# A change to a kernel

A Trainium2 kernel in Tile for eight cores. Each change is traced through the code before it is run; then its result is given, and at the end why.

## The inputs

From the reference program:

~~~python
D_MODEL = 1024
BATCH = 1
SEQ = 1024
DEPTH = 1
GDN_HEADS = 8
GDN_DK = 128
GDN_DV = 128
GDN_CONV = 4
GDN_CHUNK = 64
MLA_HEADS = 8
MLA_Q_RANK = 384
MLA_KV_RANK = 256
MLA_NOPE = 128
MLA_ROPE = 64
MLA_V = 128
ROPE_THETA = 10000.0
Q_BLOCK = 128
D_FF = 2816
FFN_CONV = 3
EPS = 1e-6
SPLIT_SIZES = (
    3 * GDN_HEADS * GDN_DK if GDN_DK == GDN_DV else 2 * GDN_HEADS * GDN_DK + GDN_HEADS * GDN_DV,
    GDN_HEADS * GDN_DV,
    GDN_HEADS,
    GDN_HEADS,
    MLA_Q_RANK,
    MLA_KV_RANK,
    MLA_ROPE,
    D_MODEL,
    D_MODEL,
)
D_IN = sum(SPLIT_SIZES)
kernel_name = "hybrid_gdn_mla_convffn_block"
_drawn_inputs = setup_float32
def setup_float32(seed: int = 0) -> dict:
    key = jax.random.key(0)
    ks = jax.random.split(key, 24)
    L, D = DEPTH, D_MODEL
    nrm = lambda k, shape, fan: jax.random.normal(k, shape, jnp.float32) * (fan ** -0.5)
    gain = lambda k, n: 1.0 + 0.05 * jax.random.normal(k, (L, n), jnp.float32)
    a_log = jnp.log(jax.random.uniform(ks[3], (L, GDN_HEADS), jnp.float32, 1.0, 16.0))
    dt = jnp.exp(jax.random.uniform(ks[4], (L, GDN_HEADS), jnp.float32, math.log(1e-3), math.log(1e-1)))
    dt_bias = dt + jnp.log(-jnp.expm1(-dt))
    return {
        "x": jax.random.normal(ks[0], (BATCH, SEQ, D), jnp.float32),
        "norm_mix_g": gain(ks[1], D),
        "w_in": nrm(ks[2], (L, D, D_IN), D),
        "conv_qkv_w": nrm(ks[5], (L, GDN_CONV, SPLIT_SIZES[0]), GDN_CONV),
        "gdn_a_log": a_log,
        "gdn_dt_bias": dt_bias,
        "gdn_norm_g": gain(ks[6], GDN_DV),
        "mla_q_norm_g": gain(ks[7], MLA_Q_RANK),
        "w_uq": nrm(ks[8], (L, MLA_Q_RANK, MLA_HEADS * (MLA_NOPE + MLA_ROPE)), MLA_Q_RANK),
        "mla_kv_norm_g": gain(ks[9], MLA_KV_RANK),
        "w_ukv": nrm(ks[10], (L, MLA_KV_RANK, MLA_HEADS * (MLA_NOPE + MLA_V)), MLA_KV_RANK),
        "w_o_gdn": nrm(ks[11], (L, GDN_HEADS * GDN_DV, D), GDN_HEADS * GDN_DV),
        "w_o_mla": nrm(ks[12], (L, MLA_HEADS * MLA_V, D), MLA_HEADS * MLA_V),
        "w_out": nrm(ks[13], (L, D, D), D),
        "norm_ffn_g": gain(ks[14], D),
        "w_up": nrm(ks[15], (L, D, 2 * D_FF), D),
        "conv_ffn_w": nrm(ks[16], (L, FFN_CONV, 2 * D_FF), FFN_CONV),
        "w_down": nrm(ks[17], (L, D_FF, D), D_FF),
        "norm_final_g": 1.0 + 0.05 * jax.random.normal(ks[18], (D,), jnp.float32),
    }
def setup_float32(seed=0):
    import zlib
    import numpy as np
    out = dict(_drawn_inputs(seed))
    spreads = {}
    factors = {'gdn_norm_g': 14.728, 'mla_q_norm_g': 8.0, 'mla_kv_norm_g': 8.0, 'norm_ffn_g': 5.809}
    for name, (base, spread) in spreads.items():
        noise = np.random.default_rng([zlib.crc32(name.encode()), seed]).standard_normal(out[name].shape)
        drawn = base * np.exp(spread * noise) if base else spread * noise
        out[name] = __import__('jax').numpy.asarray(drawn.astype(out[name].dtype))
    for name, factor in factors.items():
        out[name] = (out[name] * factor).astype(out[name].dtype)
    return out
def setup_inputs():
    return {k: jnp.asarray(v).astype(jnp.bfloat16) for k, v in setup_float32(0).items()}
~~~

## The kernel

This version passes the check below. Parts that the changes do not touch are left out, as marked.

~~~python
from contextlib import ExitStack
import numpy as np
import ml_dtypes
from concourse import mybir
import concourse.bass as bass
BF = mybir.dt.bfloat16
F = mybir.dt.float32
H = mybir.dt.float16
A = mybir.AluOpType
ACT = mybir.ActivationFunctionType
AX = mybir.AxisListType
GROUPS = [list(range(8))]
ALL = ("core_a", "core_b", "hbm")
NEG = -1.0e30
def input_shard_spec():
    return {
        "w_uq": (None, None, ALL),
        "w_ukv": (None, None, ALL),
        "gdn_a_log": (None, ALL),
        "gdn_dt_bias": (None, ALL),
    }
def _tables():
    p = np.arange(128)
    J, I = p[:, None], p[None, :]
    ident = (J == I).astype(np.float32)
# ... lines 26 to 41 left out
def kernel(tc, ins, outs):
# ... lines 43 to 51 left out
    SC = float((128 + 64) ** -0.5)
    with tc.sbuf_pool(name="cst", bufs=1) as C, tc.sbuf_pool(name="ring", bufs=6) as WR, \
# ... lines 54 to 57 left out
        E = phase0.enter_context(tc.sbuf_pool(name="early", bufs=1))
        phase = ExitStack()
        PX = phase.enter_context(tc.sbuf_pool(name="phx", bufs=1))
        phase1 = ExitStack()
        P1 = phase1.enter_context(tc.sbuf_pool(name="pha", bufs=1))
        def xs(name, dt=BF):
            return PX.tile([128, 1024], dt, name=name, tag="xs", bufs=9)
        def psa(dt=F):
            return PA.tile([128, 1024], dt, name="psa", tag="psa")
        def psb(dt=F):
            n = 512 if dt == F else 1024
            return PB.tile([128, n], dt, name="psb", tag="psb")
        def bc(ap, n):
            return ap.unsqueeze(2).to_broadcast([ap.shape[0], ap.shape[1], n])
        def bm(ap, n):
            return ap.unsqueeze(1).to_broadcast([ap.shape[0], n, ap.shape[1]])
        def v3(ap, n=128):
            return ap.rearrange("p (a b) -> p a b", b=n)
        def nosync(inst, other):
            tc.add_manual_dep(inst.ins, other.ins.name, mybir.DependencyInfo(
                mybir.DependencyClass.NoSync, mybir.DependencyReason.DATA), reason="issue order")
        def sync_on(inst, other):
            tc.add_manual_dep(inst.ins, other.ins.name, mybir.DependencyInfo(
                mybir.DependencyClass.Sync, mybir.DependencyReason.DATA), reason="after")
        nc.scalar.preload_act_table_set("natural_log_exp_and_others")
        cb = C.tile([128, cb_np.shape[1]], BF, name="cb")
        NR = 8 + 8 + 3 + 2 + 1 + 12
        rowp = C.tile([NR, 128], BF, name="rowp")
        rowf = C.tile([6, 3, 128], BF, name="rowf")
        nc.gpsimd.memset(rowf[:], 0.0)
        hd = C.tile([128, 2], BF, name="hd")
        xo = W.tile([128, 1024], BF, name="xo")
        xt = [xs("x%d" % t) for t in range(8)]
        rtab = C.tile([128, 64], F, name="rtab")
        tri = C.tile([128, 128], F, name="tri")
        nc.sync.dma_start(out=xo[:], in_=x[bass.ds(pid * 128, 128), :])
        nc.scalar.dma_start(out=cb[:, 0:128], in_=cb_d[:, 0:128])
        for a0, a1, nm, eng in ((0, 8, "norm_mix_g", nc.scalar), (8, 16, "norm_ffn_g", nc.gpsimd), (16, 19, "mla_q_norm_g", nc.gpsimd),
                                (19, 21, "mla_kv_norm_g", nc.gpsimd), (21, 22, "gdn_norm_g", nc.gpsimd)):
            eng.dma_start(out=rowp[a0:a1, :], in_=ins[nm][0].rearrange("(k p) -> k p", p=128))
        for c in range(3):
            nc.scalar.dma_start(out=rowp[22 + 4 * c:26 + 4 * c, :],
# ... lines 100 to 104 left out
        wq = P1.tile([128, 4, 8, 128], BF, name="wq")
        nc.sync.dma_start(out=wq[:, 1], in_=w_in[:, bass.ds(pid * 128 + 1024, 128)].rearrange("(k p) c -> p k c", p=128))
        wct = PX.tile([128, 8, 768], BF, name="wct", tag="wcs", bufs=1)
        wc = wct[:, :, 0:720]
        def sdma(**kw):
            late_dmas.append(nc.sync.dma_start(**kw))
            if len(late_dmas) > 1:
                nosync(late_dmas[-1], late_dmas[-2])
        wab = C.tile([128, 8, 16], BF, name="wab")
        sdma(out=wab[:], in_=w_in[:, 4096:4112].rearrange("(k p) c -> p k c", p=128))
# ... lines 115 to 122 left out
        wuq = W.tile([128, 3, 192], BF, name="wuq")
        sdma(out=wuq[:], in_=ins["w_uq"][0].rearrange("(k p) c -> p k c", p=128))
        wukv = W.tile([128, 2, 256], BF, name="wukv")
# ... lines 126 to 131 left out
        def ring(name):
            return WR.tile([128, 4, 1024], BF, name=name, tag="ring")
        def ring2(name, src):
            hs = []
            for i in range(2):
                t_ = ring(name + str(i))
                ringdma[name + str(i)] = nc.sync.dma_start(out=t_[:], in_=src[i * 512:(i + 1) * 512, :].rearrange("(k p) c -> p k c", p=128))
                hs.append(t_)
            return lambda k, c0, c1: hs[k // 4][:, k % 4, c0:c1]
        w_br = [None, None]
        w_br[0] = ring2("wbr0", w_in[:, 4816:4816 + 1024])
        for i in range(2):
            nosync(ringdma["wbr0%d" % i], late_dmas[-1])
        w_oa = ring2("w_o_gdn", ins["w_o_gdn"][0])
        w_ob = ring2("w_o_mla", ins["w_o_mla"][0])
        w_ou = ring2("w_out", ins["w_out"][0])
        ident = cb[:, 0:128]
        identh = C.tile([128, 128], H, name="identh")
        late_dve.append(nc.vector.tensor_copy(identh[:], ident))
        mask_u = cb[:, 128:256]
        mask_q = cb[:, 256:384]
        lev = [cb[:, 384 + l * 128:512 + l * 128] for l in range(7)]
        rope = cb[:, 384 + 896:384 + 896 + 1024]
        onesb = C.tile([128, 128], BF, name="onesb")
        nc.gpsimd.memset(onesb[:], 1.0)
        onesh = C.tile([128, 128], H, name="onesh")
        nc.gpsimd.memset(onesh[:], 1.0)
        onesf = C.tile([128, 128], F, name="onesf")
        nc.gpsimd.memset(onesf[:], 1.0)
        cst = C.tile([128, 4], F, name="cst")
        nc.gpsimd.memset(cst[:, 0:1], 1e-6)
        nc.gpsimd.memset(cst[:, 1:2], 4e-6)
        nc.gpsimd.memset(cst[:, 2:3], 5.12e-10)
        lnops = []
        def newton(out, in_, scale, eps):
            sh = list(in_.shape)
            v = SM.tile(sh, F, name="nv", tag="nv%d" % sh[-1])
            y = SM.tile(sh, F, name="ny", tag="ny%d" % sh[-1])
            t = SM.tile(sh, F, name="nt", tag="nt%d" % sh[-1])
            nc.vector.tensor_scalar(v[:], in_, scale, eps, A.mult, A.add)
            nc.vector.tensor_scalar(y[:].bitcast(mybir.dt.int32), v[:].bitcast(mybir.dt.int32), -0.5, 1597463007.0, A.mult, A.add)
            for i in range(2):
                nc.vector.scalar_tensor_tensor(t[:], y[:], -0.5, y[:], A.mult, A.mult)
                nc.vector.tensor_tensor(t[:], t[:], v[:], A.mult)
                last = nc.vector.scalar_tensor_tensor(out if i == 1 else y[:], t[:], 1.5, y[:], A.add, A.mult)
            return last
        pcol_ps = psa(BF)
        pcol_i = nc.tensor.transpose(pcol_ps[:, 0:NR], rowp[:], ident[0:NR, 0:NR])
        pcol = C.tile([128, NR], F, name="pcol")
        late_dve.append(nc.vector.tensor_copy(pcol[:], pcol_ps[:, 0:NR]))
        g_mix, g_ffn, g_q, g_kv = pcol[:, 0:8], pcol[:, 8:16], pcol[:, 16:19], pcol[:, 19:21]
        g_gdn = pcol[:, 21:22]
        ssx = C.tile([128, 4], F, name="ssx")
        nc.gpsimd.memset(ssx[:], 1.0)
        rx1 = C.tile([128, 1], F, name="rx1")
        rx = C.tile([128, 8, 1], F, name="rx")
        junk = E.tile([128, 8, 128], F, name="junk0", tag="trig", bufs=1)[:].rearrange("p a b -> p (a b)")
        nc.scalar.activation(junk[:, 0:512], xo[:, 0:512], ACT.Square, accum_out=ssx[:, 0:1])
        nc.vector.scalar_tensor_tensor(junk[:, 512:1024], xo[:, 512:1024], 1.0, xo[:, 512:1024], A.mult, A.mult, accum_out=ssx[:, 1:2])
        nc.vector.tensor_tensor(ssx[:, 0:1], ssx[:, 0:1], ssx[:, 1:2], A.add)
        rx1_i = newton(rx1[:], ssx[:, 0:1], 1.0 / 1024, 1e-6)
        for d_ in late_dmas:
            sync_on(d_, rx1_i)
        for d_ in late_dve:
            nosync(d_, rx1_i)
        with tc.collective(replica_groups=GROUPS, shared_outs=[rx[:]], sems=1) as cc:
            inc = cc.remote_dma_broadcast_einops(rx[:], rx1[:], remote_sem=cc.sems[0], repeat="R p f -> S p R f")
            cc.wait_inc(cc.sems[0], inc, acquire=[rx[:]], expected_ns=1500)
        dgx = P1.tile([128, 9, 128], H, name="dgx")
        nc.vector.tensor_scalar(dgx[:, 8], ident, rx1[:, 0:1], None, A.mult)
        hT = P1.tile([128, 8, 1024], BF, name="hT")
        diag = P1.tile([128, 12, 128], BF, name="diag")
        for c in (1, 0, 2):
            for j in range(4):
                nc.gpsimd.tensor_scalar(diag[:, 4 * c + j], ident, pcol[:, 22 + 4 * c + j:23 + 4 * c + j], None, A.mult)
        for t in range(8):
            ps = psb(BF)
            for k in range(8):
                tr_i = nc.tensor.transpose(ps[:, k * 128:(k + 1) * 128], xt[t][:, k * 128:(k + 1) * 128], ident)
            if t == 3:
                nosync(pcol_i, tr_i)
            dst = hT[:, :, t * 128:(t + 1) * 128]
            if t % 2 == 0:
                ev_a = nc.scalar.activation(dst, v3(ps[:]), ACT.Copy)
            else:
                ev_v = nc.vector.tensor_copy(dst, v3(ps[:]))
        wqh = {}
        def fold_g(c):
            wqh[c] = wq[:, c].bitcast(H)
            return nc.vector.tensor_tensor(wqh[c], wq[:, c], bc(g_mix, 128), A.mult)
        def proj_mm(c, nm, gg_=(0, 1)):
            pss2 = None if nm == "k" else psa()
            out = []
            for g in gg_:
                ps = psb()[:] if nm == "k" else pss2[:, g * 512:(g + 1) * 512]
                for k in range(8):
                    pj_i[0] = nc.tensor.matmul(ps, wqh[c][:, k], hT[:, k, g * 512:(g + 1) * 512], start=k == 0, stop=k == 7)
                    if k == 0 and nm == "k" and g == 1:
                        nosync(pj_i[0], rBm)
                out.append(ps)
            return out
# ... lines 233 to 236 left out
        for t in range(8):
            dgi = nc.vector.tensor_scalar(dgx[:, t], ident, rx[:, t], None, A.mult)
            nosync(dgi, fold_i)
        rB = P1.tile([128, 1024], H, name="rB")
        for g in range(2):
            ps = psb()
            rBm = nc.tensor.matmul(ps[:], onesh[:], dgx[:, 4 * g:4 * g + 4], start=True, stop=True)
            nosync(rBm, kp_i)
            rB_i = nc.scalar.activation(rB[:, g * 512:(g + 1) * 512], ps[:], ACT.Copy)
        kps += proj_mm(1, "k", (1,))
        wch = C.tile([128, 8, 16], H, name="wch")
        wch_i = nc.vector.tensor_tensor(wch[:], wab[:], bc(g_mix, 16), A.mult)
        nosync(wch_i, dgi)
        pab = psb()
        for n in range(8):
            for k in range(8):
                nc.tensor.matmul(pab[:, n * 16:(n + 1) * 16], hT[:, k, n * 128:(n + 1) * 128], wch[:, k], start=k == 0, stop=k == 7)
        ab = C.tile([128, 8, 16], F, name="ab")
        nc.vector.tensor_tensor(ab[:], v3(pab[:, 0:128], 16), rx[:].to_broadcast([128, 8, 16]), A.mult)
        abh = C.tile([128, 2, 8], F, name="abh")
        nc.vector.tensor_copy(abh[:, 0].unsqueeze(2), ab[:, :, bass.ds(pid, 1)])
        nc.vector.tensor_copy(abh[:, 1].unsqueeze(2), ab[:, :, bass.ds(pid + 8, 1)])
        hdf = C.tile([128, 2], F, name="hdf")
        nosync(nc.vector.tensor_copy(hdf[:], hd[:]), wch_i)
        ea = C.tile([128, 1], F, name="ea")
        nosync(nc.scalar.activation(ea[:], hdf[:, 0:1], ACT.Exp), rB_i)
        xa = C.tile([128, 4, 8], F, name="xa")
        nc.vector.tensor_scalar(xa[:, 0], abh[:, 0], hdf[:, 1:2], None, A.add)
        nc.vector.tensor_scalar(xa[:, 1], xa[:, 0], -1.0, None, A.mult)
        nc.vector.tensor_tensor(xa[:, 1], xa[:, 0], xa[:, 1], A.max)
        nc.scalar.activation(xa[:, 2], xa[:, 1], ACT.Exp, scale=-1.0)
        lnops.append(nc.scalar.activation(xa[:, 2], xa[:, 2], ACT.Ln, bias=1.0))
        nc.vector.tensor_scalar(xa[:, 3], xa[:, 0], 0.0, None, A.max)
        nc.vector.tensor_tensor(xa[:, 3], xa[:, 3], xa[:, 2], A.add)
        glog = C.tile([128, 8], F, name="glog")
        nc.vector.tensor_scalar(glog[:], xa[:, 3], ea[:], -1.0, A.mult, A.mult)
        act3 = {}
        zp_i = [None]
        beta = C.tile([128, 8], F, name="beta")
        def project(c, nm):
            zp = P1.tile([128, 1028], BF, name="zp" + nm, tag="zp", bufs=3)
            nc.gpsimd.memset(zp[:, 0:3], 0.0)
            pss2 = kps if nm == "k" else proj_mm(c, nm)
            for g in range(2):
                ps = pss2[g]
                zp_i[0] = nc.vector.tensor_tensor(zp[:, 3 + g * 512:3 + (g + 1) * 512], ps, rB[:, g * 512:(g + 1) * 512], A.mult)
            pc = psa()
            for g in range(2):
                for j in range(4):
                    nc.tensor.matmul(pc[:, g * 512:(g + 1) * 512], diag[:, 4 * c + j], zp[:, g * 512 + j:g * 512 + j + 512], start=j == 0, stop=j == 3)
            th = P1.tile([128, 1024], BF, name="th", tag="th", bufs=1)
            ti = nc.scalar.activation(th[:], pc[:], ACT.Tanh, scale=0.5)
            for l_ in lnops:
                nosync(ti, l_)
            s2 = W.tile([128, 1024], BF, name="act_" + nm, tag="wa", bufs=4)[:]
            nc.vector.scalar_tensor_tensor(s2[:], th[:], 1.0, pc[:], A.add, A.mult)
            act3[nm] = s2
            if nm == "k":
                ti = nc.scalar.activation(beta[:], abh[:, 1], ACT.Tanh, scale=0.5)
                for l_ in lnops:
                    nosync(ti, l_)
                nc.vector.tensor_scalar(beta[:], beta[:], 0.5, 0.5, A.mult, A.add)
        project(1, "k")
        k2T = act3["k"]
        hTo = W.tile([128, 8, 128], H, name="hTo")
        for m0 in (0, 4):
            ps = psb()
            for m in range(4):
                nc.tensor.matmul(ps[:, m * 128:(m + 1) * 128], xo[:, (m0 + m) * 128:(m0 + m + 1) * 128], dgx[:, 8], start=True, stop=True)
            nc.vector.tensor_tensor(hTo[:, m0:m0 + 4], v3(ps[:]), bc(g_mix[:, m0:m0 + 4], 128), A.mult)
        trig = E.tile([128, 8, 128], F, name="trig", tag="trig", bufs=1)
        trig_i = nc.vector.tensor_tensor(trig[:], bm(tri[:], 8), bc(glog[:], 128), A.mult)
        pgc = psb()
        nc.tensor.matmul(pgc[:, 0:8], tri[:], glog[:], start=True, stop=True)
        gcol = C.tile([128, 8], F, name="gcol")
        nc.vector.tensor_copy(gcol[:], pgc[:, 0:8])
        ngc = C.tile([128, 8], F, name="ngc")
        nc.vector.tensor_scalar(ngc[:], gcol[:], -1.0, None, A.mult)
        pG = psa()
        for g in range(2):
            nc.tensor.matmul(pG[:, g * 512:(g + 1) * 512], onesf[:], trig[:].rearrange("p a b -> p (a b)")[:, g * 512:(g + 1) * 512], start=True, stop=True)
        egr = E.tile([128, 1024], BF, name="egr")
        egr_i = nc.scalar.activation(egr[:], pG[:], ACT.Exp)
        for g in range(2):
            nc.tensor.matmul(v3(pG[:, g * 512:(g + 1) * 512]), ident, bm(mask_u, 4), start=False, stop=True, skip_group_check=True)
        gl = C.tile([128, 8], F, name="gl")
        nc.vector.tensor_copy(gl[:].unsqueeze(2), v3(pG[:])[:, :, 127:128])
        dT = E.tile([128, 1024], BF, name="dT")
        for n in range(8):
            nc.scalar.activation(dT[:, n * 128:(n + 1) * 128], pG[:, n * 128:(n + 1) * 128], ACT.Exp, bias=ngc[:, n:n + 1])
        egl = C.tile([128, 8], F, name="egl")
        nc.scalar.activation(egl[:], gl[:], ACT.Exp)
        ecol = C.tile([128, 8], F, name="ecol")
        nc.scalar.activation(ecol[:], gcol[:], ACT.Exp)
        dcol = C.tile([128, 8], F, name="dcol")
        nc.vector.tensor_tensor(dcol[:], gl[:], gcol[:], A.subtract)
        nc.scalar.activation(dcol[:], dcol[:], ACT.Exp)
        ksq = xs("ksq")
        nosync(egr_i, nc.scalar.activation(ksq[:], k2T[:], ACT.Square))
        pk = psb(BF)
        for n in range(8):
            nc.tensor.transpose(pk[:, n * 128:(n + 1) * 128], k2T[:, n * 128:(n + 1) * 128], ident)
        pss_ = psb()
        for n in range(8):
            nc.tensor.matmul(pss_[:, n:n + 1], ksq[:, n * 128:(n + 1) * 128], onesb[:, 0:1], start=True, stop=True)
        rk = C.tile([128, 8], F, name="rk")
        newton(rk[:], pss_[:, 0:8], 1.0, 4e-6)
        kt = xs("kt")
        nc.scalar.activation(kt[:], pk[:], ACT.Copy)
        rkb = C.tile([128, 3, 8], F, name="rkb")
# ... lines 347 to 354 left out
        for n in range(8):
            nc.tensor.transpose(pkb[:, n * 128:(n + 1) * 128], kb[:, n * 128:(n + 1) * 128], ident)
        kbT = xs("kbT")
        nc.scalar.activation(kbT[:], pkb[:], ACT.Copy)
# ... lines 359 to 361 left out
        U = xs("U")
        for g in range(2):
            ps = psb()
            gs = slice(g * 512, (g + 1) * 512)
            for n in range(4 * g, 4 * g + 4):
                nc.tensor.matmul(ps[:, (n % 4) * 128:(n % 4 + 1) * 128], k2T[:, n * 128:(n + 1) * 128], kbT[:, n * 128:(n + 1) * 128], start=True, stop=True)
            nc.vector.tensor_tensor(U[:, gs], ps[:], drk[:, gs], A.mult)
        def Uo_(l):
            uo = xs("Uo")
            (nc.vector if l < 2 else nc.gpsimd).tensor_tensor(v3(uo[:]), v3(U[:]), bm(lev[l], 8), A.mult)
            return uo
        Uo = [Uo_(0), Uo_(1)]
        T = [None, None]
        TT = [None, None]
        x_i = {}
        for g in range(2):
            ps = psb()
            for n in range(4 * g, 4 * g + 4):
                nc.tensor.matmul(ps[:, (n % 4) * 128:(n % 4 + 1) * 128], Uo[0][:, n * 128:(n + 1) * 128], ident, start=True, stop=True)
            T[g] = PX.tile([128, 512], BF, name="T", tag="T", bufs=4)
            nc.vector.tensor_tensor(v3(T[g][:]), bm(ident, 4), v3(ps[:]), A.subtract)
            TT[g] = PX.tile([128, 512], BF, name="TT", tag="TT", bufs=4)
            nc.vector.tensor_tensor(v3(TT[g][:]), bm(ident, 4), v3(Uo[0][:, g * 512:(g + 1) * 512]), A.subtract)
        pqk = psa()
        pq, pkv = pqk[:, 0:384], pqk[:, 512:832]
# ... lines 387 to 390 left out
        ssc = C.tile([128, 2], F, name="ssc")
        rc = C.tile([128, 2], F, name="rc")
        jc = xs("junk")
        nc.scalar.activation(jc[:, 0:384], pq[:, 0:384], ACT.Square, scale=float(384.0 ** -0.5), accum_out=ssc[:, 0:1])
        jc_i = nc.scalar.activation(jc[:, 384:640], pkv[:, 0:256], ACT.Square, scale=1.0 / 16, accum_out=ssc[:, 1:2])
# ... lines 396 to 399 left out
        kp = C.tile([128, 4, 32], F, name="kp")
# ... lines 401 to 406 left out
        for d in range(2):
            nc.vector.tensor_tensor(cn[:, 640 + 64 * d:672 + 64 * d], kp[:, 0], kp[:, 1], A.subtract)
            nc.vector.tensor_tensor(cn[:, 672 + 64 * d:704 + 64 * d], kp[:, 2], kp[:, 3], A.add)
        for l in range(1, 7):
            if l == 3:
# ... lines 412 to 414 left out
                cmy = W.tile([128, 768], H, name="cmy")
                nc.vector.tensor_tensor(v3(cmy[:, 0:640]), v3(pt[:, 0:640]), bc(pcol[:, 16:21], 128), A.mult)
                nc.vector.tensor_copy(cmy[:, 640:768], pt[:, 640:768])
                cT = W.tile([128, 8, 768], H, name="cT", tag="ct", bufs=1)
# ... lines 419 to 421 left out
                probe = C.tile([128, 1], H, name="probe")
                probe_i = nc.gpsimd.tensor_copy(probe[:], cT[:, 0, 0:1])
                for wn in ("w_o_gdn", "w_o_mla", "w_out"):
                    for i in range(2):
# ... lines 426 to 428 left out
            for g in range(2):
                ps = psb()
                for n in range(4):
                    sl = slice(n * 128, (n + 1) * 128)
                    sg_ = slice(g * 512 + n * 128, g * 512 + (n + 1) * 128)
                    nc.tensor.matmul(ps[:, sl], Uo[l][:, sg_], T[g][:, sl], start=True, stop=True)
                X = PX.tile([128, 512], BF, name="X", tag="X", bufs=3)
                x_i[l] = nc.scalar.activation(X[:], ps[:], ACT.Copy, scale=-1.0)
                if l < 6:
                    p1 = psb()
                    nc.tensor.matmul(p1[:], ident, T[g][:], start=True, stop=False)
                    for n in range(4):
                        sl = slice(n * 128, (n + 1) * 128)
                        nc.tensor.matmul(p1[:, sl], TT[g][:, sl], X[:, sl], start=False, stop=n == 3)
                    Tn = PX.tile([128, 512], BF, name="T", tag="T", bufs=4)
# ... lines 444 to 446 left out
                for n in range(4):
                    sl = slice(n * 128, (n + 1) * 128)
                    nc.tensor.matmul(p2[:, sl], X[:, sl], TT[g][:, sl], start=True, stop=True)
                TTn = PX.tile([128, 512], BF, name="TT", tag="TT", bufs=4)
                nc.vector.tensor_tensor(TTn[:], TT[g][:], p2[:], A.add)
                TT[g] = TTn
        zk_i = zp_i[0]
        for c in (0, 2, 3):
            if c == 0:
                nosync(fold_g(c), kb_i)
                continue
            wqh[c] = wq[:, c].bitcast(H)
            for k in range(8):
                nosync(nc.scalar.activation(wqh[c][:, k], wq[:, c, k], ACT.Copy, scale=g_mix[:, k:k + 1]), jc_i if c == 2 else x_i[1])
        project(0, "q")
        project(2, "v")
        q2T, v2T = act3["q"], act3["v"]
        gg = W.tile([128, 1024], H, name="gg", tag="wa", bufs=4)[:]
        hg = C.tile([128, 1], F, name="hg")
        nc.vector.tensor_scalar(hg[:], g_gdn, 0.5, None, A.mult)
        ps = psa()
        for n in range(8):
            for k in range(8):
                nc.tensor.matmul(ps[:, n * 128:(n + 1) * 128], hT[:, k, n * 128:(n + 1) * 128], wqh[3][:, k], start=k == 0, stop=k == 7)
        for g in range(2):
            gs = slice(g * 512, (g + 1) * 512)
            th = P1.tile([128, 512], H, name="thg", tag="thg", bufs=1)
            zg = P1.tile([128, 512], H, name="zg", tag="zg", bufs=1)
            for n in range(4 * g, 4 * g + 4):
                nc.scalar.activation(zg[:, (n % 4) * 128:(n % 4 + 1) * 128], ps[:, n * 128:(n + 1) * 128], ACT.Copy, scale=rx[:, n])
            ti = nc.scalar.activation(th[:], zg[:], ACT.Tanh, scale=0.5)
            for l_ in lnops:
                nosync(ti, l_)
            nc.vector.scalar_tensor_tensor(gg[:, gs], th[:], 1.0, zg[:], A.add, A.mult)
        phase1.close()
        S2 = phase1.enter_context(tc.sbuf_pool(name="phb", bufs=1, reuse_waits="tile"))
        rht = PX.tile([128, 8, 768], BF, name="rht", tag="wcs", bufs=1)
        vbk, kda, dq = rht[:, :, 0:256], rht[:, :, 256:512], rht[:, :, 512:768]
        pool_i = nc.gpsimd.tensor_tensor(vbk[:, :, 128:256], v3(kt[:]), bc(rkb[:, 1], 128), A.mult)
        nosync(pool_i, probe_i)
        nosync(nc.gpsimd.tensor_tensor(kda[:, :, 0:128], v3(kt[:]), bc(rkb[:, 2], 128), A.mult), probe_i)
        for n in range(8):
            nosync(nc.gpsimd.tensor_scalar(dq[:, n, 0:128], ident, egl[:, n:n + 1], None, A.mult), probe_i)
        pv = psb(BF)
        for n in range(8):
            nc.tensor.transpose(pv[:, n * 128:(n + 1) * 128], v2T[:, n * 128:(n + 1) * 128], ident)
        hb = C.tile([128, 8], F, name="hb")
        nc.vector.tensor_scalar(hb[:], beta[:], 0.5, None, A.mult)
        nc.vector.tensor_tensor(vbk[:, :, 0:128], v3(pv[:]), bc(hb[:], 128), A.mult)
        for g in range(2):
            ps = psb()
            for n in range(4 * g, 4 * g + 4):
                nc.tensor.matmul(ps[:, (n % 4) * 128:(n % 4 + 1) * 128], k2T[:, n * 128:(n + 1) * 128], q2T[:, n * 128:(n + 1) * 128], start=True, stop=True)
            nc.vector.tensor_tensor(kda[:, 4 * g:4 * g + 4, 128:256], v3(ps[:]), v3(drk[:, g * 512:(g + 1) * 512]), A.mult)
        nc.vector.tensor_tensor(dq[:, :, 128:256], v3(q2T[:]), v3(egr[:]), A.mult)
        qsq = xs("qsq")
        nc.scalar.activation(qsq[:], q2T[:], ACT.Square, scale=0.128)
        pqs = psb()
        for n in range(8):
            nc.tensor.matmul(pqs[:, n:n + 1], qsq[:, n * 128:(n + 1) * 128], onesb[:, 0:1], start=True, stop=True)
        qs = C.tile([128, 8], F, name="qs")
        nc.vector.tensor_copy(qs[:], pqs[:, 0:8])
        uw = S2.tile([128, 8, 256], BF, name="uw")
        PMT = S2.tile([128, 8, 256], BF, name="PMT")
        for n2 in range(4):
            ps = psb()
            for i in range(2):
                n = 2 * n2 + i
                nc.tensor.matmul(ps[:, i * 256:(i + 1) * 256], TT[n // 4][:, (n % 4) * 128:(n % 4 + 1) * 128], vbk[:, n], start=True, stop=True)
            dst = uw[:, 2 * n2:2 * n2 + 2].rearrange("p a b -> p (a b)")
            if n2 % 2:
                nc.scalar.activation(dst, ps[:], ACT.Copy)
            else:
                nc.vector.tensor_copy(dst, ps[:])
            ps = psb()
            for i in range(2):
                n = 2 * n2 + i
                nc.tensor.matmul(ps[:, i * 256:(i + 1) * 256], uw[:, n, 128:256], kda[:, n], start=True, stop=False)
                nc.tensor.matmul(ps[:, i * 256:(i + 1) * 256], ident, dq[:, n], start=False, stop=True)
            dst = PMT[:, 2 * n2:2 * n2 + 2].rearrange("p a b -> p (a b)")
            if n2 % 2:
                nc.vector.tensor_copy(dst, ps[:])
            else:
                nc.scalar.activation(dst, ps[:], ACT.Copy)
        S = [None]
        for n in range(7):
            ps = psb()
            nc.tensor.matmul(ps[:, 0:128], kda[:, n, 0:128], uw[:, n, 0:128], start=True, stop=n == 0)
            if n > 0:
                nc.tensor.matmul(ps[:, 0:128], PMT[:, n, 0:128], S[n][:], start=False, stop=True)
            sn = S2.tile([128, 128], BF, name="S", tag="S", bufs=8)
            nc.vector.tensor_copy(sn[:], ps[:, 0:128])
            S.append(sn)
        so_a = W.tile([128, 8, 128], H, name="so_a")
        so_b = W.tile([128, 8, 128], H, name="so_b")
        cfw = C.tile([128, 3, 6], F, name="cfw")
        for j in range(3):
            pf = psb(BF)
            nc.tensor.transpose(pf[:, 0:6], rowf[:, j], ident[0:6, 0:6])
            nc.vector.tensor_copy(cfw[:, j, 0:3], pf[:, 0:3])
            nc.vector.tensor_scalar(cfw[:, j, 3:6], pf[:, 3:6], 0.5, None, A.mult)
        sig = {}
        def branch(b):
            sg = W.tile([128, 8, 128], H, name="sig%d" % b)
            ps = psa()
            for m in range(8):
                for k in range(8):
                    nc.tensor.matmul(ps[:, m * 128:(m + 1) * 128], w_br[b](k, m * 128, (m + 1) * 128), hTo[:, k], start=k == 0, stop=k == 7)
                if m % 4 == 3:
                    ti = nc.scalar.activation(sg[:, m - 3:m + 1], v3(ps[:, (m - 3) * 128:(m + 1) * 128]), ACT.Tanh, scale=0.5)
                    for l_ in lnops:
                        nosync(ti, l_)
            nc.vector.tensor_scalar(sg[:], sg[:], 0.5, 0.5, A.mult, A.add)
            sig[b] = sg
        wsw = E.tile([128, 3, 128], BF, name="wsw")
        nc.gpsimd.tensor_copy(wsw[:, :, 0:64], wuq[:, :, 128:192])
        nc.gpsimd.tensor_scalar(wsw[:, :, 64:96], wuq[:, :, 160:192], -1.0, None, A.mult)
        nc.gpsimd.tensor_copy(wsw[:, :, 96:128], wuq[:, :, 128:160])
        qn = E.tile([128, 1024], H, name="qn")
        qp = E.tile([128, 1024], H, name="qp")
        kn = E.tile([128, 1024], H, name="kn")
        for nm, w_, r0, nj in (("kn", lambda j: wukv[:, j, 0:128], 3, 2), ("qn", lambda j: wuq[:, j, 0:128], 0, 3), ("qp", lambda j: wsw[:, j], 0, 3)):
            ps = psa()
            for g in range(2):
                for j in range(nj):
                    mm = nc.tensor.matmul(v3(ps[:, g * 512:(g + 1) * 512]), w_(j), cT[:, 4 * g:4 * g + 4, (r0 + j) * 128:(r0 + j + 1) * 128], start=j == 0, stop=j == nj - 1)
            if nm == "qp":
                nc.vector.tensor_tensor(qp[:], ps[:], rope, A.mult)
            else:
                nc.scalar.activation((kn if nm == "kn" else qn)[:], ps[:], ACT.Copy)
        vv = E.tile([128, 8, 128], BF, name="vv")
        ps = psa()
# ... lines 579 to 588 left out
        so_s = C.tile([128, 8], F, name="so_s")
        og = S2.tile([128, 1024], BF, name="og")
        osq = S2.tile([128, 512], BF, name="osq")
        for g in range(2):
            po = psb()
            for n in range(4 * g, 4 * g + 4):
                sl = slice((n % 4) * 128, (n % 4 + 1) * 128)
                if n > 0:
                    nc.tensor.matmul(po[:, sl], PMT[:, n, 128:256], S[n][:], start=True, stop=False)
                nc.tensor.matmul(po[:, sl], kda[:, n, 128:256], uw[:, n, 0:128], start=n == 0, stop=True)
            for n in range(4 * g, 4 * g + 4):
                sl = slice((n % 4) * 128, (n % 4 + 1) * 128)
                nc.scalar.activation(osq[:, sl], po[:, sl], ACT.Square, accum_out=so_s[:, n:n + 1])
            nc.vector.tensor_tensor(og[:, g * 512:(g + 1) * 512], po[:], gg[:, g * 512:(g + 1) * 512], A.mult)
        nc.vector.tensor_tensor(so_s[:], so_s[:], qs[:], A.add)
        ro = C.tile([128, 8], F, name="ro")
        newton(ro[:], so_s[:], 1.0 / 128, 5.12e-10)
        mx = C.tile([128, 8, 4], F, name="mx")
        pis = {}
        def scores(i):
# ... lines 609 to 611 left out
            for c0 in range(0, nw, 512):
                c1 = min(nw, c0 + 512)
                last = c1 == nw
                nc.tensor.matmul(ps[:, c0:c1], qn[:, isl], kn[:, c0:c1], start=True, stop=False)
                nc.tensor.matmul(v3(ps[:, c0:c1]), qp[:, isl], cT[:, c0 // 128:c1 // 128, 640:768], start=False, stop=not last)
            nc.tensor.matmul(ps[:, isl], ident, mask_q, start=False, stop=True)
            nc.vector.tensor_reduce(mx[:, i, 0:1], ps[:, 0:nw], AX.X, A.max)
            nc.vector.tensor_scalar(mx[:, i, 1:2], mx[:, i, 0:1], -SC, None, A.mult)
            pi = S2.tile([128, nw], BF, name="pi%d" % i)
            nc.scalar.activation(pi[:, 0:nw], ps[:, 0:nw], ACT.Exp, scale=SC, bias=mx[:, i, 1:2], accum_out=mx[:, i, 2:3])
            nc.vector.reciprocal(mx[:, i, 3:4], mx[:, i, 2:3])
            dgr = S2.tile([128, 128], H, name="dgr%d" % i)
            nc.vector.tensor_scalar(dgr[:], ident, mx[:, i, 3:4], None, A.mult)
            pis[i] = (pi, dgr)
        def attend(i):
            nw = (i + 1) * 128
            pi, dgr = pis[i]
            pT = S2.tile([128, 1024], BF, name="pT", tag="pT", bufs=3)
            for c0 in range(0, nw, 512):
                c1 = min(nw, c0 + 512)
                pp = psb()
                for j in range(c0 // 128, c1 // 128):
                    nc.tensor.matmul(pp[:, j * 128 - c0:(j + 1) * 128 - c0], pi[:, j * 128:(j + 1) * 128], dgr[:], start=True, stop=True)
                if c0 == 0:
                    nc.scalar.activation(pT[:, c0:c1], pp[:, 0:c1 - c0], ACT.Copy)
# ... lines 637 to 642 left out
        order = (7, 3, 6, 2, 5, 1, 4, 0)
        for t in range(10):
            if t < 8:
                scores(order[t])
            if t >= 2:
                sob_i = attend(order[t - 2])
            if t == 2:
                branch(0)
            if t == 6:
                    on_ = S2.tile([128, 1024], H, name="on_")
                    pot = psb(H)
                    for n in range(8):
                        nc.gpsimd.tensor_scalar(on_[:, n * 128:(n + 1) * 128], og[:, n * 128:(n + 1) * 128], ro[:, n:n + 1], None, A.mult)
                        nc.tensor.transpose(pot[:, n * 128:(n + 1) * 128], on_[:, n * 128:(n + 1) * 128], identh)
                    nc.vector.tensor_scalar(so_a[:], v3(pot[:]), hg[:], None, A.mult)
        branch(1)
        rec = []
        waits = []
        for so, nm in ((so_a, "ao_a"), (so_b, "ao_b")):
            ao = W.tile([128, 8, 128], H, name=nm)
            with tc.collective(replica_groups=GROUPS, shared_outs=[ao[:]], sems=1) as cc:
                inc = cc.remote_dma_broadcast_einops(ao[:], so[:], remote_sem=cc.sems[0], rearrange="R p S f -> S p R f")
                cc.wait_inc(cc.sems[0], inc, acquire=[ao[:]])
            rec.append(ao)
        phase1.close()
# ... lines 668 to 670 left out
        C2 = phase.enter_context(tc.sbuf_pool(name="phc2", bufs=1, reuse_waits="tile"))
        S2 = phase.enter_context(tc.sbuf_pool(name="phc3", bufs=1, reuse_waits="tile"))
        wup = W.tile([128, 8, 768], BF, name="wup", tag="ct", bufs=1)[:, :, 0:704]
        wuh = C2.tile([128, 8, 704], H, name="wuh")
        wdn = C2.tile([128, 3, 1024], BF, name="wdn")
        gfin = {64: C2.tile([128, 512], BF, name="gfin64"), 32: C2.tile([128, 256], BF, name="gfin32")}
        pair = C2.tile([128, 2, 128], F, name="pair")
# ... lines 678 to 689 left out
        mT = W.tile([128, 1024], H, name="mT", tag="wa", bufs=4)[:].rearrange("p (a b) -> p a b", b=128)
        yb = W.tile([128, 1024], H, name="yb", tag="wa", bufs=4)[:].rearrange("p (a b) -> p a b", b=128)
        first_ya = None
        for ph, (wt, ao) in enumerate(((w_oa, rec[0]), (w_ob, rec[1]))):
            for m0 in (0, 4):
                ps = psb()
                for m in range(4):
                    for h in range(8):
                        mm = nc.tensor.matmul(ps[:, m * 128:(m + 1) * 128], wt(h, (m0 + m) * 128, (m0 + m + 1) * 128), ao[:, h], start=h == 0, stop=h == 7)
                        if first_ya is None:
                            first_ya = mm
# ... lines 701 to 704 left out
                if ph == 0:
                    yb_i = nc.vector.tensor_tensor(yb[:, m0:m0 + 4], pv3, sig[0][:, m0:m0 + 4], A.mult)
                else:
                    if m0 == 0:
                        for k in range(3):
                            nosync(nc.vector.tensor_scalar(wuh[:, k], wup[:, k], g_ffn[:, k:k + 1], None, A.mult), yb_i)
                    tm = SM.tile([128, 4, 128], H, name="tm", bufs=2)
                    nc.vector.tensor_tensor(tm[:], pv3, sig[1][:, m0:m0 + 4], A.mult)
                    mT_i = nc.vector.tensor_tensor(mT[:, m0:m0 + 4], tm[:], yb[:, m0:m0 + 4], A.add)
        x2s = C1.tile([128, 8, 128], BF, name="x2s")
        xa, x2qs = [], []
        x2p = [psb(), psb()]
        for gi in range(2):
            for hh in range(2):
                for m in range(4):
                    k = 4 * gi + m
                    o_ = x2p[gi][:, m * 128:(m + 1) * 128]
                    if hh == 0:
                        nc.tensor.matmul(o_, xo[:, k * 128:(k + 1) * 128], ident, start=m == 0, stop=False, skip_group_check=True)
                    for h in range(4 * hh, 4 * hh + 4):
                        nc.tensor.matmul(o_, w_ou(h, k * 128, (k + 1) * 128), mT[:, h], start=False, stop=h == 7, skip_group_check=True)
        for gi in range(2):
            m0 = 4 * gi
            ps = x2p[gi]
            x2q = C1.tile([128, 512], BF, name="x2q%d" % gi)
            x2q_i = nc.vector.tensor_copy(x2q[:], ps[:])
            nc.scalar.activation(x2s[:, m0:m0 + 4], v3(ps[:]), ACT.Square)
            xag = C1.tile([128, 8, 512], BF, name="xa%d" % gi)
            xa.append(xag)
            x2qs.append(x2q)
        for k in range(3, 8):
            nosync(nc.vector.tensor_scalar(wuh[:, k], wup[:, k], g_ffn[:, k:k + 1], None, A.mult), x2q_i)
        pss = psb()
        for k in range(8):
            nc.tensor.matmul(pss[:, 0:128], onesb[:], x2s[:, k], start=k == 0, stop=k == 7)
        r2 = C1.tile([128, 128], F, name="r2")
        newton(r2[:], pss[:, 0:128], 1.0 / 1024, 1e-6)
        r2b = C1.tile([128, 8, 128], F, name="r2b")
        with tc.collective(replica_groups=GROUPS, shared_outs=[xa[0][:], xa[1][:], r2b[:]], sems=3) as cc:
            sends = ((xa[0], x2qs[0]), (xa[1], x2qs[1]), (r2b, r2))
            incs = []
            for i, (dst, src) in enumerate(sends):
                if i == 2:
                    cc.wait_inc(cc.sems[0], incs[0], acquire=[xa[0][:]], expected_ns=3500)
                incs.append(cc.remote_dma_broadcast_einops(dst[:], src[:], remote_sem=cc.sems[i], repeat="R p f -> S p R f"))
            cc.wait_inc(cc.sems[1], incs[1], acquire=[xa[1][:]], expected_ns=2000)
            cc.wait_inc(cc.sems[2], incs[2], acquire=[r2b[:]], expected_ns=2000)
        ub = C1.tile([128, 6, 1026], H, name="ub")
        nc.vector.memset(ub[:, :, 0:2], 0.0)
        CH = ((0, 64), (512, 32), (768, 32))
        r2f = r2b[:].rearrange("p a b -> p (a b)")
        gTs, parts, recvs, fos, alls = [], [], [], [], []
        def xin(k, r0, n):
            return xa[k // 4][:, r0 // 128:(r0 + n) // 128, (k % 4) * 128:(k % 4 + 1) * 128]
        def finish(gT, t, np_, n, t0, t1, t2):
            nc.vector.tensor_tensor(t0, t0, t1, A.add)
            nc.vector.tensor_tensor(t0, t0, t2, A.add)
            th = S2.tile([128, 512], H, name="fth", tag="fth", bufs=2)[0:np_, 0:n]
            nc.scalar.activation(th, t0[:, 0], ACT.Tanh, scale=0.5)
            nc.vector.scalar_tensor_tensor(th, th, 1.0, t0[:, 0], A.add, A.mult)
            nc.vector.tensor_tensor(gT[0:np_, t, 0:n], th, t0[:, 1], A.mult)
        def up(ci):
            c0, R = CH[ci]
            n = 8 * R
            gT = C1.tile([128, 3, 512], H, name="gT%d" % ci, tag="gT", bufs=2)
# ... lines 770 to 790 left out
            for t in range(3):
                np_ = 128 if t < 2 else 96
                t0 = S2.tile([128, 2, 512], H, name="t0", tag="t0", bufs=2)[0:np_, :, 0:n]
                t1 = S2.tile([128, 2, 512], H, name="t1", tag="t1", bufs=2)[0:np_, :, 0:n]
                t2 = S2.tile([128, 2, 512], H, name="t2", tag="t2", bufs=2)[0:np_, :, 0:n]
                for s_ in range(2):
# ... lines 797 to 802 left out
                    if s_ == 1 and ci == 0:
                        nc.gpsimd.tensor_scalar(t1[:, s_], u[:, 1 + c0:1 + c0 + n], cfw[0:np_, 1, st:st + 1], None, A.mult)
                    else:
                        nc.scalar.activation(t1[:, s_], u[:, 1 + c0:1 + c0 + n], ACT.Copy, scale=cfw[0:np_, 1, st:st + 1])
# ... lines 807 to 811 left out
        def in_order(mm):
            if pe_last[0] is not None:
                nosync(mm, pe_last[0])
        def xbuf(nm, ci, m):
            w_ = 8 * CH[ci][1]
            if ci < 2:
                b_ = ring("%s%d" % (nm, ci))[:].rearrange("p a b -> p (a b)")[:, 0:8 * w_]
            else:
                b_ = S2.tile([128, 8 * w_], BF, name="%s%d" % (nm, ci))[:]
            return b_.rearrange("p (a b) -> p a b", a=8)
# ... lines 822 to 845 left out
        def send_part(cc, i, ci):
            return cc.remote_dma_broadcast_einops(recvs[ci], parts[ci], remote_sem=cc.sems[i], rearrange="R p S f -> S p R f")
        def send_out(cc, i, ci):
            return cc.remote_dma_broadcast_einops(alls[ci], fos[ci][:], remote_sem=cc.sems[i], repeat="R p f -> S p R f")
        def fin(ci):
# ... lines 851 to 853 left out
            res = S2.tile([128, 8, R], BF, name="res%d" % ci)
# ... lines 855 to 865 left out
            x3 = S2.tile([128, nd, nh, R], BF, name="x3_%d" % ci)
# ... lines 867 to 870 left out
            jf = S2.tile([128, 512], BF, name="jf", tag="jf", bufs=1)
            ssf = C.tile([128, 1], F, name="ssf%d" % ci)
# ... lines 873 to 875 left out
            rf = C.tile([128, 1], F, name="rf%d" % ci)
            newton(rf[:], pq2[:, 0:1], 1.0 / 1024, 1e-6)
            fo = S2.tile([128, n], BF, name="fo%d" % ci)
            nc.vector.scalar_tensor_tensor(fo[:], pt[:, 0:n], rf[:], gfin[R][:], A.mult, A.mult)
            fos.append(fo)
        def store(ci):
            c0, R = CH[ci]
            n = 8 * R
            for h in range(128 // R):
                (nc.sync if h % 2 == 0 else nc.scalar).dma_start(
                    out=outs[0][0][c0:c0 + n, h * n:(h + 1) * n].rearrange("(s p) f -> p s f", p=R),
                    in_=alls[ci][h * R:(h + 1) * R])
# ... lines 888 to 893 left out
            def issue(i, f, ci):
                incs[i] = f(cc, i, ci)
            def wait(i, b_, ns):
                cc.wait_inc(cc.sems[i], incs[i], acquire=[b_], expected_ns=ns)
# ... lines 898 to 923 left out
~~~

## The check

Each version is built for the chip and then run in the instruction-level simulator with its race detector on. The run must end, and the outputs must be finite and agree with the reference within bounds. A version can fail by a data race, a semaphore race, a deadlock, NaN or inf, wrong values, a read of memory that it has not written, or a refusal by the build. The simulator fills memory that was never written with NaN and refuses most reads of bytes that still belong to an earlier tile. Tile gives a tile its slot at its first write; tiles of one tag take their slots in the order in which the code first writes them, while other ready work may be reordered; a deadlock over slots is found when the kernel is built.

## Change 1, to the kernel above

~~~diff
--- before.py
+++ after.py
@@ -477,7 +477,7 @@
             ti = nc.scalar.activation(th[:], zg[:], ACT.Tanh, scale=0.5)
             for l_ in lnops:
                 nosync(ti, l_)
-            nc.vector.scalar_tensor_tensor(gg[:, gs], th[:], 1.0, zg[:], A.add, A.mult)
+            gg_i = nc.vector.scalar_tensor_tensor(gg[:, gs], th[:], 1.0, zg[:], A.add, A.mult)
         phase1.close()
         S2 = phase1.enter_context(tc.sbuf_pool(name="phb", bufs=1, reuse_waits="tile"))
         rht = PX.tile([128, 8, 768], BF, name="rht", tag="wcs", bufs=1)
@@ -517,7 +517,9 @@
             if n2 % 2:
                 nc.scalar.activation(dst, ps[:], ACT.Copy)
             else:
-                nc.vector.tensor_copy(dst, ps[:])
+                uw_i = nc.vector.tensor_copy(dst, ps[:])
+                if n2 == 0:
+                    nosync(gg_i, uw_i)
             ps = psb()
             for i in range(2):
                 n = 2 * n2 + i
@@ -652,7 +654,7 @@
                     on_ = S2.tile([128, 1024], H, name="on_")
                     pot = psb(H)
                     for n in range(8):
-                        nc.gpsimd.tensor_scalar(on_[:, n * 128:(n + 1) * 128], og[:, n * 128:(n + 1) * 128], ro[:, n:n + 1], None, A.mult)
+                        nc.vector.tensor_scalar(on_[:, n * 128:(n + 1) * 128], og[:, n * 128:(n + 1) * 128], ro[:, n:n + 1], None, A.mult)
                         nc.tensor.transpose(pot[:, n * 128:(n + 1) * 128], on_[:, n * 128:(n + 1) * 128], identh)
                     nc.vector.tensor_scalar(so_a[:], v3(pot[:]), hg[:], None, A.mult)
         branch(1)
~~~

### Trace

1. The hunks in order.
 - Hunk 1 names the gate product `gg_i`. After the loop it is the g=1 instance, which writes `gg[:, 512:1024]` and reads `th` (tag "thg", bufs=1) and `zg` (tag "zg", bufs=1), both P1 tiles.
 - Hunk 2 names the even-n2 copies `uw_i` and, at n2=0 only, calls `nosync(gg_i, uw_i)`. Both are VectorE instructions.
 - Hunk 3 moves eight `on_` products from GpSimd to VectorE: 128 columns each, `og` bf16 in, `ro` fp32 scalar, `on_` fp16 out.

2. Which way does the new edge point? `nosync(late_dmas[-1], late_dmas[-2])` puts the first argument after the second, and `nosync(ti, l_)` does likewise. So `gg_i` must issue after the n2=0 copy, although it is traced earlier. Such a backward-looking edge is already used: `nosync(egr_i, nc.scalar.activation(ksq[:], ...))` holds an earlier traced instruction behind a later one.

3. Question: does `uw_i` need `gg_i` through data? At n2=0 it reads PSUM from `TT[0]` and `vbk[:, 0]`, `vbk[:, 1]`. `vbk[:, :, 0:128]` comes from `pv` and `hb`, so from `v2T` and `beta`. `vbk[:, :, 128:256]` comes from `kt` and `rkb` on GpSimd, after `probe_i`, whose `cT` exchange is fed by `cmy`. None reads `gg`; its first printed reader is `og`, after the state loop. There is no data cycle.

4. Question: is there a cycle through single-buffered tiles? The g=0 product is not held by the edge, so zg and thg free up for g=1. The g=1 `zg` copies and tanh then run on ScalarE. The gate's `psa` tile is read only by those `zg` copies, so its banks are released without `gg_i`. Between gate and `uw_i` the PSUM requests are psb tiles (`pv`, two score tiles, `pqs`, the uw tile), read by vbk, kda, qs and the copy, none behind `gg_i`. The tag "wa" is given out as k, q, v, gg; gg's first write is the g=0 product, so that order stands.

5. Question: is there a cycle through reused SBUF? `phase1.close()` ends P1, and `uw` is the first S2 tile written, by `uw_i` itself. If `uw` lay on the bytes of thg or zg, its write would need `gg_i` finished while `gg_i` waits for it: a deadlock. S2 opens with `reuse_waits="tile"`, which by its name waits per overlapped tile rather than for the whole pool.

6. The positions, taken in code order. P1 begins with `wq`, 4*8*128*2 = 8192 bytes; then dgx 2304, hT 16384, diag 3072, rB 2048, zp 3*2056, th 2048, and only then thg and zg, about 40 KB in. `uw` takes 8*256*2 = 4096 bytes at the front of S2, and `PMT` the next 4096: both over `wq`. The last readers of `wq` are the `wqh[3]` matmuls, which run before the zg copies and need no `gg_i`. The printed S2 tiles come to about 33 KB (pi 9216, pT 6144, uw and PMT 8192, the rest smaller), short of thg. Some P1 or S2 lines may be among those left out, yet `uw` being first in S2 keeps it far from zg under this order.

7. Correctness of the delayed write: `og` reads both halves of `gg`, and Tile tracks that read after write whichever slot `gg_i` takes in the VectorE queue. The edge adds no semaphore.

8. Hunk 3: every operand is in SBUF, `ro` is a `[128, 1]` fp32 pointer scalar, and the output `on_` is fp16 in SBUF. The Trainium skill's VectorE page allows such a scalar, read per partition at its own dtype. All operands start at partition 0, so the different-quadrant hazard does not arise. `ro` is written by `newton` and `og` by VectorE before this code; Tile supplies the waits, including those the transposes of `on_` need. TensorE writes `pot` and VectorE reads it afterwards: VectorE never needs `pot` to produce `on_`, so the queue closes no loop. No edge named the removed GpSimd instructions, and the fp32 arithmetic is kept.

9. Weighing: the riskiest access is the first write of `uw` in space freed from P1 while `gg_i` still holds thg and zg. What closes it is `reuse_waits="tile"` together with `wq` being the first P1 tile. Placement by the allocator is the remaining doubt, and its failure would be a deadlock. The forecast is a pass.

Verdict before the run: it passes the check (chance of passing: 77 in 100).

### Result

The version deadlocked.

~~~text
concourse.bass_interp.DeadlockException: Deadlock detected!
Tile psa_1428 (needed by I-1429, InstMatmult from kernel.py::556) is waiting for a slot of tag 'psa' (without tag= or offset=, a tile's tag is its name) of pool 'psa' (bufs=2); all of that tag's slots are held by psa_1367, psa_1391.
Tile w_out0_197 (needed by I-198, InstDMACopy from kernel.py::138) is waiting for a slot of tag 'ring' of pool 'ring' (bufs=6); all of that tag's slots are held by w_o_gdn0_189, w_o_gdn1_191, w_o_mla0_193, w_o_mla1_195, wbr00_185, wbr01_187.
If the tiles on a line above must be live at the same time, raise bufs= for their tag or give some of them another tag.
Core 0, ins I-200, InstDMACopy from kernel.py::138 deadlocked waiting for instruction I-198, InstDMACopy from kernel.py::138 to start in instruction I-200
Core 0, ins I-1114, InstTensorScalarPtr from kernel.py::480 deadlocked waiting for instruction I-1173, InstTensorCopy from kernel.py::520 to start in instruction I-1114
Core 0, ins I-1115, BassTilePoolBoundary (release boundary of pool pha) from kernel.py::481 deadlocked waiting for instruction I-1114, InstTensorScalarPtr from kernel.py::480 to complete in instruction I-1115
Core 0, ins I-1115, BassTilePoolBoundary (release boundary of pool pha) from kernel.py::481 deadlocked waiting for instruction I-2832, BassTileRelease from test.py::544 to start in instruction I-1115
Core 0, ins I-1115, BassTilePoolBoundary (release boundary of pool pha) from kernel.py::481 deadlocked waiting for instruction I-2833, BassTileRelease from test.py::544 to start in instruction I-1115
Core 0, ins I-1116, BassTilePoolBoundary (alloc boundary of pool phb) from kernel.py::482 deadlocked waiting for instruction I-1115, BassTilePoolBoundary (release boundary of pool pha) from kernel.py::481 to start in instruction I-1116
[cut]
~~~

## Trying a fix

I-1114, the g=1 gate product `gg_i`, waits to start for I-1173, the n2=0 copy `uw_i`. That copy is the first write of `uw`, a tile of pool `phb`. The alloc boundary I-1116 of `phb` waits for the release boundary I-1115 of `pha`, and I-1115 waits for I-1114 to complete, because `gg_i` reads `th` and `zg` of `pha`. The last link, from I-1173 to I-1116, lies past the cut and is likely. The byte positions of single tiles do not matter here: pool boundaries close the loop. The psa and ring lines likely follow from stalled readers. `nosync(gg_i, uw_i)` set it off. A repair needs a VectorE instruction after the gate that uses no `phb` tile. The `qs` copy is the last printed one before the `uw` copies: it reads PSUM and writes pool C.

~~~diff
--- before.py
+++ after.py
@@ -506,5 +506,5 @@
             nc.tensor.matmul(pqs[:, n:n + 1], qsq[:, n * 128:(n + 1) * 128], onesb[:, 0:1], start=True, stop=True)
         qs = C.tile([128, 8], F, name="qs")
-        nc.vector.tensor_copy(qs[:], pqs[:, 0:8])
+        nosync(gg_i, nc.vector.tensor_copy(qs[:], pqs[:, 0:8]))
         uw = S2.tile([128, 8, 256], BF, name="uw")
         PMT = S2.tile([128, 8, 256], BF, name="PMT")
@@ -518,7 +518,5 @@
                 nc.scalar.activation(dst, ps[:], ACT.Copy)
             else:
-                uw_i = nc.vector.tensor_copy(dst, ps[:])
-                if n2 == 0:
-                    nosync(gg_i, uw_i)
+                nc.vector.tensor_copy(dst, ps[:])
             ps = psb()
             for i in range(2):
~~~

The `qs` copy depends on `pqs`, `qsq` and `q2T`, none of which reads `gg` or a `phb` tile, so `gg_i` can issue, `pha` can close and `uw` can be written. No tile or semaphore is added. The remaining risk is a slot of tag "xs" or "psb" that some left-out line ties to the gate, or a fault of the moved `on_` products that the deadlock hid. Neither shows in the printed lines, so a pass is likely. Chance of passing: 86 in 100.

The patched version passed the check.

The run confirms that `gg_i` can wait for the `qs` copy, so the patch cures the fault; it was not run on a chip. It gives up the hold behind the n2=0 copy. The move of `on_` stays, but no run tested it alone. "A repair needs" is too strong: the loop can be broken at another link. The reading of the psa line rests on left-out lines of `scores`.

## Why change 1 failed

The rule that decides the case is that the alloc boundary of a pool that lies on the bytes of the closed pool waits for the release boundary of that closed pool, and that one waits for the last use of the old pool's tiles, though S2 carries `reuse_waits="tile"`. The message prints these two waits. The link from the copy to the alloc boundary lies past its cut and is read from the code, where `uw` is a tile of `phb`. An order edge counts in that chain like a data dependency. Before the change the same boundaries stood, but no edge held the gate product behind a write into the new pool.

On a chip. The build stops while the instructions are being ordered, so no program exists and nothing reaches a chip.

The trace in hindsight. Step 5 went wrong. It asked about a loop through reused SBUF, then dismissed it: `reuse_waits="tile"`, "which by its name waits per overlapped tile rather than for the whole pool". That was a guess from a keyword. Step 6 then built on it with byte positions of single tiles, which do not enter into the cycle; its addresses also assumed that pools are laid out in code order.

Before the run, the printed order showed the danger: `phase1.close()` stands between the gate product and the opening of S2, and the edge reached across it. Step 4 looked at tile tags and PSUM, so it missed the boundary too.

Steps 2 and 3 hold: the edge points the way step 2 says, and there is no data cycle. Steps 7 and 8 hold as far as the passing run of the patched version reaches, since it keeps the `on_` products on VectorE. Step 9's verdict rested on step 5, and the doubt that it named, placement by the allocator, is not what failed.

To carry over. When an order edge holds back an instruction that uses a tile of a closing pool, check that the instruction it waits for neither writes a tile of the pool opened after the close nor depends on such a write; here the pool boundaries closed the cycle even with `reuse_waits="tile"`.
